# Norm statistics without the epsilon seed matmul, and a reordered tail of the PEER value product that interleaves the last tiles, the gathered part and the squares

A Trainium2 kernel in Tile, reviewed for correctness before it was run.

## The reference

~~~python
import jax, jax.numpy as jnp
from jax import lax
import numpy as np
D_MODEL = 1024
BATCH = 1
SEQ = 256
DEPTH = 2
HEAD_DIM = 64
ROT_DIM = HEAD_DIM // 4
ROPE_THETA = 500000.0
NSA_HEADS = 8
NSA_KV_HEADS = 2
NSA_GROUP = NSA_HEADS // NSA_KV_HEADS
CMP_LEN = 32
CMP_STRIDE = 16
CMP_HID = 2 * HEAD_DIM
SLC_LEN = 64
SLC_TOPN = 16
WIN = 512
MOBA_HEADS = 8
MOBA_BLOCK = 256
MOBA_TOPK = 3
Q_CHUNK = 64
PEER_HEADS = 8
PEER_NKEYS = 128
PEER_EXPERTS = PEER_NKEYS * PEER_NKEYS
PEER_QDIM = 256
PEER_TOPK = 16
PEER_CHUNK = 128
RMS_EPS = 1e-6
NEG = -1e30
SEL_FORCE = 1e4
NSA_Q = NSA_HEADS * HEAD_DIM
NSA_KV = NSA_KV_HEADS * HEAD_DIM
MOBA_W = MOBA_HEADS * HEAD_DIM
IN_COLS = NSA_Q + 6 * NSA_KV + 3 * NSA_HEADS + 3 * MOBA_W + 2 * D_MODEL
kernel_name = "hybrid_nsa_moba_peer_adaln"
def rms_norm(x, g):
    xf = x.astype(jnp.float32)
    y = xf * lax.rsqrt(jnp.mean(xf * xf, axis=-1, keepdims=True) + RMS_EPS)
    return (y * g.astype(jnp.float32)).astype(x.dtype)
def partial_rope(x, pos):
    half = ROT_DIM // 2
    inv = ROPE_THETA ** (-jnp.arange(half, dtype=jnp.float32) / half)
    ang = pos.astype(jnp.float32)[:, None] * inv[None, :]
    cos = jnp.cos(ang)[None, :, None, :].astype(x.dtype)
    sin = jnp.sin(ang)[None, :, None, :].astype(x.dtype)
    x1, x2, rest = x[..., :half], x[..., half:ROT_DIM], x[..., ROT_DIM:]
    return jnp.concatenate([x1 * cos - x2 * sin, x2 * cos + x1 * sin, rest], axis=-1)
def masked_softmax(s, mask):
    s = jnp.where(mask, s.astype(jnp.float32), NEG)
    m = jnp.max(s, axis=-1, keepdims=True)
    p = jnp.where(mask, jnp.exp(s - m), 0.0)
    return p / jnp.maximum(jnp.sum(p, axis=-1, keepdims=True), 1e-30)
def split_cols(x, sizes):
    out, o = [], 0
    for n in sizes:
        out.append(x[..., o:o + n])
        o += n
    return out
def nsa_compress(k, pe, w1, w2):
    b, s = k.shape[:2]
    nc = (s - CMP_LEN) // CMP_STRIDE + 1
    idx = jnp.arange(nc)[:, None] * CMP_STRIDE + jnp.arange(CMP_LEN)[None, :]
    blk = k[:, idx] + pe[None, None, :, None, :]
    blk = jnp.transpose(blk, (0, 1, 3, 2, 4)).reshape(b, nc, NSA_KV_HEADS, CMP_LEN * HEAD_DIM)
    return jax.nn.gelu(blk @ w1) @ w2
def nsa_attention(q_rot, q_raw, kc, vc, ks, vs, kw, vw, gates):
    b, s = q_rot.shape[:2]
    nc = kc.shape[1]
    ns = s // SLC_LEN
    n_sel = min(SLC_TOPN, ns)
    scale = HEAD_DIM ** -0.5
    c_start = jnp.arange(nc) * CMP_STRIDE
    cmp_end = c_start + CMP_LEN - 1
    s_start = jnp.arange(ns) * SLC_LEN
    overlap = jnp.maximum(
        jnp.minimum(c_start[:, None] + CMP_LEN, s_start[None, :] + SLC_LEN)
        - jnp.maximum(c_start[:, None], s_start[None, :]), 0).astype(jnp.float32) / CMP_LEN
    ks_blk = ks.reshape(b, ns, SLC_LEN, NSA_KV_HEADS, HEAD_DIM).transpose(0, 3, 1, 2, 4)
    vs_blk = vs.reshape(b, ns, SLC_LEN, NSA_KV_HEADS, HEAD_DIM).transpose(0, 3, 1, 2, 4)
    kw_pad = jnp.pad(kw, ((0, 0), (WIN, 0), (0, 0), (0, 0)))
    vw_pad = jnp.pad(vw, ((0, 0), (WIN, 0), (0, 0), (0, 0)))
    bi = jnp.arange(b)[:, None, None, None]
    hi = jnp.arange(NSA_KV_HEADS)[None, :, None, None]
    blk_id = jnp.arange(ns)
    def chunk(i):
        s0 = i * Q_CHUNK
        t = s0 + jnp.arange(Q_CHUNK)
        qr = lax.dynamic_slice_in_dim(q_rot, s0, Q_CHUNK, 1).reshape(b, Q_CHUNK, NSA_KV_HEADS, NSA_GROUP, HEAD_DIM)
        qu = lax.dynamic_slice_in_dim(q_raw, s0, Q_CHUNK, 1).reshape(b, Q_CHUNK, NSA_KV_HEADS, NSA_GROUP, HEAD_DIM)
        g = lax.dynamic_slice_in_dim(gates, s0, Q_CHUNK, 1)
        sc = jnp.einsum('bqkgd,bckd->bkgqc', qu, kc).astype(jnp.float32) * scale
        p_c = masked_softmax(sc, cmp_end[None, :] <= t[:, None])
        o_c = jnp.einsum('bkgqc,bckd->bqkgd', p_c.astype(vc.dtype), vc)
        imp = jnp.einsum('bkgqc,cn->bkqn', p_c, overlap)
        cur = t // SLC_LEN
        valid = blk_id[None, :] <= cur[:, None]
        forced = (blk_id[None, :] == 0) | (blk_id[None, :] == cur[:, None]) | (blk_id[None, :] == cur[:, None] - 1)
        score = jnp.where(valid, jnp.where(forced, SEL_FORCE, imp), NEG)
        vals, idx = lax.top_k(score, n_sel)
        ok = vals > NEG * 0.5
        kg = ks_blk[bi, hi, idx]
        vg = vs_blk[bi, hi, idx]
        kpos = idx[..., None] * SLC_LEN + jnp.arange(SLC_LEN)
        smask = (ok[..., None] & (kpos <= t[None, None, :, None, None])).reshape(b, NSA_KV_HEADS, 1, Q_CHUNK, n_sel * SLC_LEN)
        ss = jnp.einsum('bqkgd,bkqnld->bkgqnl', qr, kg).reshape(b, NSA_KV_HEADS, NSA_GROUP, Q_CHUNK, n_sel * SLC_LEN)
        p_s = masked_softmax(ss.astype(jnp.float32) * scale, smask)
        p_s = p_s.reshape(b, NSA_KV_HEADS, NSA_GROUP, Q_CHUNK, n_sel, SLC_LEN).astype(vg.dtype)
        o_s = jnp.einsum('bkgqnl,bkqnld->bqkgd', p_s, vg)
        kwc = lax.dynamic_slice_in_dim(kw_pad, s0, WIN + Q_CHUNK, 1)
        vwc = lax.dynamic_slice_in_dim(vw_pad, s0, WIN + Q_CHUNK, 1)
        wpos = s0 - WIN + jnp.arange(WIN + Q_CHUNK)
        wmask = (wpos[None, :] <= t[:, None]) & (wpos[None, :] > t[:, None] - WIN) & (wpos[None, :] >= 0)
        sw = jnp.einsum('bqkgd,bjkd->bkgqj', qr, kwc).astype(jnp.float32) * scale
        p_w = masked_softmax(sw, wmask)
        o_w = jnp.einsum('bkgqj,bjkd->bqkgd', p_w.astype(vwc.dtype), vwc)
        shp = (b, Q_CHUNK, NSA_HEADS, HEAD_DIM)
        return (g[..., 0:1] * o_c.reshape(shp) + g[..., 1:2] * o_s.reshape(shp) + g[..., 2:3] * o_w.reshape(shp))
    out = lax.map(chunk, jnp.arange(s // Q_CHUNK))
    return jnp.transpose(out, (1, 0, 2, 3, 4)).reshape(b, s, NSA_Q)
def moba_attention(q, k, v):
    b, s = q.shape[:2]
    nb = -(-s // MOBA_BLOCK)
    pad = nb * MOBA_BLOCK - s
    n_top = min(MOBA_TOPK, nb)
    scale = HEAD_DIM ** -0.5
    k_pad = jnp.pad(k, ((0, 0), (0, pad), (0, 0), (0, 0)))
    v_pad = jnp.pad(v, ((0, 0), (0, pad), (0, 0), (0, 0)))
    k_blk = k_pad.reshape(b, nb, MOBA_BLOCK, MOBA_HEADS, HEAD_DIM).transpose(0, 3, 1, 2, 4)
    v_blk = v_pad.reshape(b, nb, MOBA_BLOCK, MOBA_HEADS, HEAD_DIM).transpose(0, 3, 1, 2, 4)
    k_mean = jnp.mean(k_blk.astype(jnp.float32), axis=3)
    bi = jnp.arange(b)[:, None, None, None]
    hi = jnp.arange(MOBA_HEADS)[None, :, None, None]
    def chunk(i):
        s0 = i * Q_CHUNK
        t = s0 + jnp.arange(Q_CHUNK)
        cur = s0 // MOBA_BLOCK
        qc = lax.dynamic_slice_in_dim(q, s0, Q_CHUNK, 1)
        gs = jnp.einsum('bqhd,bhnd->bhqn', qc.astype(jnp.float32), k_mean)
        gs = jnp.where(jnp.arange(nb) < cur, gs, NEG)
        vals, idx = lax.top_k(gs, n_top)
        ok = vals > NEG * 0.5
        kg = k_blk[bi, hi, idx]
        vg = v_blk[bi, hi, idx]
        s_sel = jnp.einsum('bqhd,bhqnld->bhqnl', qc, kg).reshape(b, MOBA_HEADS, Q_CHUNK, n_top * MOBA_BLOCK)
        m_sel = jnp.broadcast_to(ok[..., None], (b, MOBA_HEADS, Q_CHUNK, n_top, MOBA_BLOCK)).reshape(b, MOBA_HEADS, Q_CHUNK, n_top * MOBA_BLOCK)
        k_own = lax.dynamic_slice_in_dim(k_pad, cur * MOBA_BLOCK, MOBA_BLOCK, 1)
        v_own = lax.dynamic_slice_in_dim(v_pad, cur * MOBA_BLOCK, MOBA_BLOCK, 1)
        opos = cur * MOBA_BLOCK + jnp.arange(MOBA_BLOCK)
        s_own = jnp.einsum('bqhd,blhd->bhql', qc, k_own)
        m_own = jnp.broadcast_to(opos[None, :] <= t[:, None], (b, MOBA_HEADS, Q_CHUNK, MOBA_BLOCK))
        scores = jnp.concatenate([s_sel, s_own], axis=-1).astype(jnp.float32) * scale
        p = masked_softmax(scores, jnp.concatenate([m_sel, m_own], axis=-1)).astype(v.dtype)
        p_sel = p[..., :n_top * MOBA_BLOCK].reshape(b, MOBA_HEADS, Q_CHUNK, n_top, MOBA_BLOCK)
        p_own = p[..., n_top * MOBA_BLOCK:]
        return jnp.einsum('bhqnl,bhqnld->bqhd', p_sel, vg) + jnp.einsum('bhql,blhd->bqhd', p_own, v_own)
    out = lax.map(chunk, jnp.arange(s // Q_CHUNK))
    return jnp.transpose(out, (1, 0, 2, 3, 4)).reshape(b, s, MOBA_W)
def token_mixer(h, w_in, cmp_pe, cmp_w1, cmp_w2, w_up_nsa, w_up_moba, w_out):
    b, s, _ = h.shape
    pos = jnp.arange(s, dtype=jnp.int32)
    proj = h @ w_in
    sizes = (NSA_Q, NSA_KV, NSA_KV, NSA_KV, NSA_KV, NSA_KV, NSA_KV, 3 * NSA_HEADS,
             MOBA_W, MOBA_W, MOBA_W, D_MODEL, D_MODEL)
    nq, kc, vc, ks, vs, kw, vw, ng, mq, mk, mv, gn, gm = split_cols(proj, sizes)
    nq = nq.reshape(b, s, NSA_HEADS, HEAD_DIM)
    kvh = lambda z: z.reshape(b, s, NSA_KV_HEADS, HEAD_DIM)
    mh = lambda z: z.reshape(b, s, MOBA_HEADS, HEAD_DIM)
    kc = nsa_compress(kvh(kc), cmp_pe[0], cmp_w1[0], cmp_w2[0])
    vc = nsa_compress(kvh(vc), cmp_pe[1], cmp_w1[1], cmp_w2[1])
    nsa_gates = jax.nn.sigmoid(ng).reshape(b, s, NSA_HEADS, 3)
    o_nsa = nsa_attention(partial_rope(nq, pos), nq, kc, vc, partial_rope(kvh(ks), pos), kvh(vs),
                          partial_rope(kvh(kw), pos), kvh(vw), nsa_gates)
    o_moba = moba_attention(partial_rope(mh(mq), pos), partial_rope(mh(mk), pos), mh(mv))
    y = jax.nn.sigmoid(gn) * (o_nsa @ w_up_nsa) + jax.nn.sigmoid(gm) * (o_moba @ w_up_moba)
    return y @ w_out
def peer_ffn(h, wq, k1, k2, u, v):
    b, s, d = h.shape
    half = PEER_QDIM // 2
    tokens = h.reshape(-1, PEER_CHUNK, d)
    def chunk(ht):
        q = (ht @ wq).reshape(PEER_CHUNK, PEER_HEADS, 2, half)
        s1 = jnp.einsum('thd,nd->thn', q[:, :, 0], k1).astype(jnp.float32)
        s2 = jnp.einsum('thd,nd->thn', q[:, :, 1], k2).astype(jnp.float32)
        v1, i1 = lax.top_k(s1, PEER_TOPK)
        v2, i2 = lax.top_k(s2, PEER_TOPK)
        cand = (v1[..., :, None] + v2[..., None, :]).reshape(PEER_CHUNK, PEER_HEADS, PEER_TOPK * PEER_TOPK)
        vals, ci = lax.top_k(cand, PEER_TOPK)
        e = (jnp.take_along_axis(i1, ci // PEER_TOPK, axis=-1) * PEER_NKEYS
             + jnp.take_along_axis(i2, ci % PEER_TOPK, axis=-1))
        gate = jax.nn.softmax(vals, axis=-1).astype(ht.dtype)
        act = jax.nn.gelu(jnp.einsum('td,thkd->thk', ht, u[e]))
        return jnp.einsum('thk,thkd->td', gate * act, v[e])
    return lax.map(chunk, tokens).reshape(b, s, d)
def setup_inputs(seed: int = 0) -> dict:
    key = jax.random.key(seed)
    ks = jax.random.split(key, 20)
    nrm = lambda k, shape, sc: jax.random.normal(k, shape, jnp.float32) * sc
    D = D_MODEL
    return {
        "x": nrm(ks[0], (BATCH, SEQ, D), 1.0),
        "c": nrm(ks[1], (BATCH, D), 1.0),
        "w_ada": nrm(ks[2], (DEPTH, D, 6 * D), 0.5 * D ** -0.5),
        "b_ada": nrm(ks[3], (DEPTH, 6 * D), 0.02),
        "g_attn": 1.0 + nrm(ks[4], (DEPTH, D), 0.02),
        "g_ffn": 1.0 + nrm(ks[5], (DEPTH, D), 0.02),
        "w_in": nrm(ks[6], (DEPTH, D, IN_COLS), D ** -0.5),
        "cmp_pe": nrm(ks[7], (DEPTH, 2, CMP_LEN, HEAD_DIM), 0.1),
        "cmp_w1": nrm(ks[8], (DEPTH, 2, CMP_LEN * HEAD_DIM, CMP_HID), (CMP_LEN * HEAD_DIM) ** -0.5),
        "cmp_w2": nrm(ks[9], (DEPTH, 2, CMP_HID, HEAD_DIM), CMP_HID ** -0.5),
        "w_up_nsa": nrm(ks[10], (DEPTH, NSA_Q, D), NSA_Q ** -0.5),
        "w_up_moba": nrm(ks[11], (DEPTH, MOBA_W, D), MOBA_W ** -0.5),
        "w_out": nrm(ks[12], (DEPTH, D, D), D ** -0.5),
        "peer_wq": nrm(ks[13], (DEPTH, D, PEER_HEADS * PEER_QDIM), D ** -0.5),
        "peer_k1": nrm(ks[14], (DEPTH, PEER_NKEYS, PEER_QDIM // 2), (PEER_QDIM // 2) ** -0.5),
        "peer_k2": nrm(ks[15], (DEPTH, PEER_NKEYS, PEER_QDIM // 2), (PEER_QDIM // 2) ** -0.5),
        "peer_u": nrm(ks[16], (DEPTH, PEER_EXPERTS, D), D ** -0.5),
        "peer_v": nrm(ks[17], (DEPTH, PEER_EXPERTS, D), PEER_HEADS ** -0.5),
        "g_final": 1.0 + nrm(ks[18], (D,), 0.02),
    }
def reference(x, c, w_ada, b_ada, g_attn, g_ffn, w_in, cmp_pe, cmp_w1, cmp_w2, w_up_nsa, w_up_moba,
              w_out, peer_wq, peer_k1, peer_k2, peer_u, peer_v, g_final):
    sc_c = jax.nn.silu(c)
    for l in range(DEPTH):
        mod = sc_c @ w_ada[l] + b_ada[l]
        sh1, sc1, ga1, sh2, sc2, ga2 = jnp.split(mod, 6, axis=-1)
        h = rms_norm(x, g_attn[l]) * (1.0 + sc1[:, None, :]) + sh1[:, None, :]
        x = x + ga1[:, None, :] * token_mixer(h, w_in[l], cmp_pe[l], cmp_w1[l], cmp_w2[l],
                                              w_up_nsa[l], w_up_moba[l], w_out[l])
        h = rms_norm(x, g_ffn[l]) * (1.0 + sc2[:, None, :]) + sh2[:, None, :]
        x = x + ga2[:, None, :] * peer_ffn(h, peer_wq[l], peer_k1[l], peer_k2[l], peer_u[l], peer_v[l])
    return rms_norm(x, g_final)
_drawn_inputs = setup_inputs
def setup_inputs(seed=0):
    import zlib
    import numpy as np
    out = dict(_drawn_inputs(seed))
    spreads = {}
    factors = {'b_ada': 2.944, 'g_attn': 8.0, 'g_ffn': 4.499, 'cmp_pe': 6.523, 'g_final': 2.91}
    for name, (base, spread) in spreads.items():
        noise = np.random.default_rng([zlib.crc32(name.encode()), seed]).standard_normal(out[name].shape)
        drawn = base * np.exp(spread * noise) if base else spread * noise
        out[name] = __import__('jax').numpy.asarray(drawn.astype(out[name].dtype))
    for name, factor in factors.items():
        out[name] = (out[name] * factor).astype(out[name].dtype)
    return out
~~~

## The kernel before

This version passed the check below.

Parts that the change does not touch are left out, as marked.

~~~python
from itertools import chain
import numpy as np
import concourse.bacc as bacc
import concourse.bass as bass
import concourse.tile as tile
from concourse import mybir
from concourse.bass_utils import run_bass_kernel_spmd
F32 = mybir.dt.float32
F32R = mybir.dt.float32r
BF16 = mybir.dt.bfloat16
I32 = mybir.dt.int32
U32 = mybir.dt.uint32
AF = mybir.ActivationFunctionType
OP = mybir.AluOpType
AX = mybir.AxisListType
PSUM = bass.MemoryType.PSUM
D = 1024
SEQ = 256
DEPTH = 2
KC = 8
NT = 2
EPS = 1e-6
NEG = -1e30
SCALE = 0.125
NI = 128
PARTS = ((64, 2), (32, 4))
NG = sum(n for n, _ in PARTS)
ND = SEQ - NG
LOTS = NG
WIDE = 24576
NEXP = 128 * 128
W1 = 13
W2 = 8
UNIT = 1024
PIECES = 10
DEEP = 8
MD = 0
OD = 0
SD = (0, 1, 2)
QROW = 99
ROOMS = 14
AHEAD = QROW - (ROOMS * UNIT + ND - 1) // ND
F0 = 1
PAT = [(0, 2, 1), *[(1, 2, 1)] * 6]
FETCH_PACE = (0.8, 0.8)
SLACK = 1.5
BIAS = 1.2
T_Q = 2.7
T_U = 2.2
PLAN = "PDDD"
NOH = 4
ND_ = 3
NGB = 4
GE = 6
GP = 4
HAND = 9
CUTS = {NI - 6: 1, NI - 3: 2, NI - 2: 3}
V_PACE = (1.25, 8, 0.74)
BG = (1, 0.7)
N0 = 2
C01 = 0
C23 = 1
TH = 4
TL = 3
W4 = 4
CT = 2
SQ = 3
LATE = 0.3
U_W1 = 0
U_CMP = 4
U_KV = 8
U_NQ = 12
U_MQ = 16
U_MK = 20
U_MV = 24
U_GATE = 28
U_UP = 44
U_OUT = 52
U_WQ = 60
U_END = 76
C_ID, C_MASK, C_IOTA, C_COS, C_SIN, C_MC, C_M01, C_SELP, C_SELR, C_I50, C_STK, C_END = np.cumsum(
    [0, 128, 128, 128, 32, 32, 32, 32, 2, 8, 50, NG]).tolist()
V_C = 0
V_L = 8
V_LN = 48 + 8 + 8 + 32
V_GF = V_L + DEPTH * V_LN
V_END = V_GF + 8
S_W2K, S_W2V, S_K1, S_K2, S_NG, S_END = np.cumsum([0, 128, 64, 128, 128, 192]).tolist()
CAND_N = [16 // (a + 1) for a in range(8)]
CAND_OFF = np.cumsum([0] + CAND_N).tolist()
NCAND = CAND_OFF[-1] + 8
def ring_tiles():
    rooms = [*range(ROOMS), *[None] * DEEP]
    last, out = {}, {}
    for n in range(NI):
        while rooms and rooms[0] is not None and n > AHEAD + rooms[0] * UNIT // ND:
            rooms.pop(0)
        b = rooms.pop(0)
        rooms.append(b)
        if b is not None:
            out[n] = (b, last.get(b, -1))
            last[b] = n
    return out
class Build:
    def __init__(self, nc, tc, ctx, a, out):
        self.nc, self.tc, self.a, self.out = nc, tc, a, out
        pool = lambda name, bufs, **k: ctx.enter_context(tc.tile_pool(name=name, bufs=bufs, **k))
        self.cp = pool("const", 1)
        self.big = pool("big", 1)
        self.st = pool("stream", 1)
        self.wk = pool("work", 2)
        self.ps = pool("psum", 8, space=PSUM)
    def bank(self, dt=F32):
        return self.ps.tile([128, 512], dt, name="bank", tag="bank")
    def wide(self):
        return self.big.tile([128, WIDE], F32, name="wide", tag="wide", bufs=1)
    def side(self, dt):
        return self.big.tile([128, 8 * UNIT], dt, name="side", tag="side", bufs=1)
    def load_consts(self):
        nc, cp = self.nc, self.cp
        self.xT = cp.tile([128, KC, SEQ], F32, name="xT")
        self.vec = cp.tile([128, V_END], F32, name="vec")
        self.cst = cp.tile([128, C_END], F32, name="cst")
        self.mod = [cp.tile([128, 48], F32, name=f"mod{l}") for l in range(DEPTH)]
        self.small = [None] * DEPTH
        self.ones = cp.tile([128, 128], F32, name="ones")
        nc.gpsimd.memset(self.ones, 1.0)
        self.epst = cp.tile([128, 1], F32, name="epst")
        nc.gpsimd.memset(self.epst, EPS)
        self.epsd = cp.tile([1, 128], F32, name="epsd")
        nc.gpsimd.memset(self.epsd, EPS * D)
        self.bg = iter(())
        self.subs, self.put_off = [], False
        self.ss = None
        nc.sync.dma_start(self.vec, self.a["vec"])
        nc.sync.dma_start(self.cst, self.a["cst"])
        c = self.vec[:, V_C:V_C + 8]
        e = cp.tile([128, 8], F32, name="silu_e")
        nc.scalar.activation(e, c, AF.Exp, scale=-1.0)
        nc.vector.tensor_scalar(e, e, 1.0, None, op0=OP.add)
        nc.vector.reciprocal(e, e)
        self.sc = cp.tile([128, 8], F32, name="silu_c")
        nc.vector.tensor_mul(self.sc, c, e)
        self.load_sqrt()
        self.ident = self.cst[:, C_ID:C_ID + 128]
        self.iota = self.cst[:, C_IOTA:C_IOTA + 128]
        self.stack = self.cst[:, C_STK:C_STK + NG]
        nc.sync.dma_start(self.xT, self.a["xT"].rearrange("p (k t) -> p k t", k=KC))
        room = self.side(F32)
        self.begin = self.ada_steps(0, (1, 0), [room[:, i * UNIT:(i + 1) * UNIT] for i in range(8)], True)
        self.prepare(0)
        self.next[0](4, -1, most=0)
        next(self.begin)()
        self.S = self.layout_mixer(0)
        for s in self.silu_c():
            s()
        for k in range(KC):
            self.sum_sq(k)()
        for n in range(N0):
            next(self.begin)()
        self.rms_rstd()
        self.identb = cp.tile([128, 128], BF16, name="identb")
        nc.gpsimd.tensor_copy(self.identb, self.ident)
        self.iotab = cp.tile([1, 128], BF16, name="iotab")
        nc.gpsimd.tensor_copy(self.iotab, self.iota[0:1])
        w = 4 * ND_
        self.stepb = cp.tile([128, 128], BF16, name="stepb")
        nc.gpsimd.memset(self.stepb[:, :w], 0.0)
        nc.gpsimd.tensor_sub(self.stepb[:, w:], self.identb[:, w:], self.identb[:, :128 - w])
        self.onesb = cp.tile([1, 128], BF16, name="onesb")
        nc.gpsimd.memset(self.onesb, 1.0)
        self.maskb = cp.tile([128, 256], BF16, name="maskb")
        nc.gpsimd.memset(self.maskb[:, :128], 0.0)
        nc.gpsimd.tensor_copy(self.maskb[:, 128:], self.cst[:, C_MASK:C_MASK + 128])
    def first_norm(self):
        want = self.next[0]
        nc, m, v = self.nc, self.mod[0], self.vec[:, V_L:]
        def before(k, part):
# ... lines 179 to 185 left out
            elif part == 1:
                if 2 * k + 1 >= N0:
                    next(self.begin)()
                nc.vector.tensor_scalar(gs[:, k:k + 1], m[:, 8 + k:9 + k], v[:, 8 + k:9 + k], 1.0, op0=OP.add, op1=OP.add)
                nc.vector.tensor_add(m[:, k:k + 1], m[:, k:k + 1], v[:, k:k + 1])
                nc.vector.tensor_mul(gs[:, k:k + 1], gs[:, k:k + 1], v[:, 48 + k:49 + k])
        gs = self.wk.tile([128, 8], F32, name="gs", tag="gs")
        self.norm_mod(0, 0, before, gs)
        self.load_small(0)
    def silu_c(self):
        nc = self.nc
        ds = {}
        def diag(h):
            ds[h] = []
            for j in range(4):
                if j % 2 == 0:
                    x = self.wk.tile([128, SEQ], F32, name="diag", tag="t2", bufs=3)
                ds[h].append(x[:, j % 2 * 128:j % 2 * 128 + 128])
                nc.vector.tensor_scalar(ds[h][j], self.ident, self.sc[:, 4 * h + j:4 * h + j + 1], None, op0=OP.mult)
        def spread(h):
            p = self.bank()
            for j in range(4):
                nc.tensor.matmul(p[:, j * 128:(j + 1) * 128], self.ones, ds[h][j], start=True, stop=True)
            nc.scalar.activation(self.S["silu"][:, h * 512:(h + 1) * 512], p, AF.Copy)
        for h in range(2):
            yield lambda h=h: diag(h)
            yield lambda h=h: spread(h)
    def load_sqrt(self):
        t = self.wk.tile([128, 1], F32, name="early", tag="early")
        self.nc.scalar.activation(t, self.epst, AF.Abs_reciprocal_sqrt)
    def ada_steps(self, l, parts, bufs, mixed=False):
        nc = self.nc
        todo = [s * 8 + j for s in parts for j in range(8)]
        if mixed:
            todo = [s * 8 + j for j in range(8) for s in parts]
        buf = lambda n: bufs[n % len(bufs)]
        def load(n):
            if n < len(todo):
                nc.sync.dma_start(buf(n), self.a["w_ada"][l, todo[n]])
        def step(n):
            u = todo[n]
            nc.vector.scalar_tensor_tensor(buf(n), buf(n), 1.0, self.S["silu"], op0=OP.mult, op1=OP.mult,
                                           accum_out=self.mod[l][:, u:u + 1])
            load(n + len(bufs))
            if u % 8 == 7 and not mixed:
                b = V_L + l * V_LN
                m = self.mod[l][:, u - 7:u + 1]
                nc.vector.tensor_add(m, m, self.vec[:, b + u - 7:b + u + 1])
        def first():
            for n in range(len(bufs)):
                load(n)
        yield first
        for n in range(len(todo)):
            yield lambda n=n: step(n)
    def tick(self):
        self.due += self.bg_pace
        if self.due >= 1:
            self.due -= 1
            s = next(self.bg, None)
            if s is not None:
                s()
    def sum_sq(self, k, lo=0, hi=SEQ, sq=None):
        if sq is None:
            sq = self.wk.tile([128, SEQ], F32, name="sq", tag="t2", bufs=3)[:, :hi - lo]
        self.nc.scalar.activation(sq, self.xT[:, k, lo:hi], AF.Square)
        return lambda: self.sum_chunk(sq, lo, hi, k)
    def sum_chunk(self, sq, lo, hi, k):
        if self.ss is None:
            self.ss = self.bank()
            self.nc.tensor.matmul(self.ss[:, :SEQ], self.epsd, self.ones[0:1, 0:1].to_broadcast([1, SEQ]), start=True,
                                  stop=False, skip_group_check=True)
        self.nc.tensor.matmul(self.ss[:, lo:hi], self.ones, sq, start=False, stop=k == KC - 1, skip_group_check=True)
    def busy(self, n):
        p = self.bank()
        for _ in range(n):
            self.nc.tensor.matmul(p, self.identb, self.maskb[:, None, :].to_broadcast([128, 2, 256]), start=True,
                                  stop=True)
    def rms_rstd(self, fill=0):
        nc = self.nc
        p, self.ss = self.ss[:, :SEQ], None
        r = self.rstd = self.wk.tile([128, SEQ], F32, name="rstd", tag="rstd", bufs=1)
        q = self.wk.tile([128, SEQ], F32, name="rms", tag="t2", bufs=3)
        nc.scalar.activation(r, p, AF.Abs_reciprocal_sqrt, scale=1.0 / D)
        nc.vector.tensor_mul(q, r, r)
        nc.vector.scalar_tensor_tensor(q, q, -0.5 / D, p, op0=OP.mult, op1=OP.mult)
        nc.vector.scalar_tensor_tensor(r, q, 1.5, r, op0=OP.add, op1=OP.mult)
        self.busy(fill)
    def norm_scale(self, l, which):
        g = self.vec[:, V_L + l * V_LN + 48 + 8 * which:][:, :8]
        self.gs = self.wk.tile([128, 8], F32, name="gs", tag="gs")
        self.nc.vector.scalar_tensor_tensor(self.gs, self.mod[l][:, 24 * which + 8:24 * which + 16], 1.0, g, op0=OP.add,
                                            op1=OP.mult)
    def norm_mod(self, l, which, before=None, gs=None):
        nc = self.nc
        m = self.mod[l][:, 24 * which:24 * which + 24]
        if not before:
            gs = self.gs
        hHL = [self.st.tile([128, KC // 2, 2, SEQ], F32R, name="hHL", tag="h", bufs=2) for _ in range(2)]
        self.h = [hHL[k // 4][:, k % 4] for k in range(KC)]
        if which:
            self.norm_whole(gs, m)
            return
        hs = {}
        by_pool = range(KC) if before else ()
        for k in range(KC + 1):
            if k < KC:
                if before and not k:
                    before(0, 0)
                    before(0, 1)
                if before and k + 1 < KC:
                    before(k + 1, 0)
                h = hs[k] = self.wk.tile([128, SEQ], F32, name="h", tag="t2", bufs=3)
                nc.vector.scalar_tensor_tensor(h, self.xT[:, k], gs[:, k:k + 1], self.rstd, op0=OP.mult, op1=OP.mult)
                if before and k + 1 < KC:
                    before(k + 1, 1)
                nc.scalar.activation(self.h[k][:, 0], h, AF.Identity, bias=m[:, k:k + 1])
                if k in by_pool:
                    nc.scalar.activation(h, h, AF.Identity, bias=m[:, k:k + 1])
                    nc.gpsimd.tensor_sub(self.h[k][:, 1], h, self.h[k][:, 0].bitcast(F32))
            if k and k - 1 not in by_pool:
                nc.vector.scalar_tensor_tensor(self.h[k - 1][:, 1], hs.pop(k - 1), m[:, k - 1:k],
                                               self.h[k - 1][:, 0].bitcast(F32), op0=OP.add, op1=OP.subtract)
    def norm_whole(self, gs, m):
        nc = self.nc
        self.whole = self.st.tile([128, KC, SEQ], F32, name="whole", tag="whole", bufs=1)
        for k in range(KC + 1):
            if k < KC:
                h = self.wk.tile([128, SEQ], F32, name="h", tag="t2", bufs=3)
                nc.vector.scalar_tensor_tensor(h, self.xT[:, k], gs[:, k:k + 1], self.rstd, op0=OP.mult, op1=OP.mult)
                nc.scalar.activation(self.h[k][:, 0], h, AF.Identity, bias=m[:, k:k + 1])
                nc.scalar.activation(self.whole[:, k], h, AF.Identity, bias=m[:, k:k + 1])
            if k:
                nc.vector.tensor_sub(self.h[k - 1][:, 1], self.whole[:, k - 1], self.h[k - 1][:, 0].bitcast(F32))
    def piece(self, dt):
        return self.st.tile([128, UNIT], dt, name="piece", tag="piece", bufs=PIECES)
    def raw(self):
        return self.piece(F32)
    def feed(self, srcs, early, plain=(), elsewhere=(), vec_share=lambda i: i % 2):
# ... lines 324 to 328 left out
        def load(until, most):
            while nxt[0] < len(srcs) and (len(loaded) < most or nxt[0] <= until):
                i = nxt[0]
                nxt[0] += 1
                if i not in raws and i not in elsewhere:
                    raws[i] = self.raw()[:, :width[i]]
                    nc.sync.dma_start(raws[i], srcs[i])
                    loaded.add(i)
        def cut(i, pool):
            if i >= len(srcs) or i in Hs or i in plain:
# ... lines 339 to 341 left out
            nc.scalar.activation(Hs[i], raws[i], AF.Copy)
            eng = nc.gpsimd if pool or vec_share(i) else nc.vector
            self.subs.append(lambda: eng.tensor_sub(Ls[i], raws[i], Hs[i].bitcast(F32)))
            loaded.discard(i)
            if not self.put_off:
                self.flush()
        def want(i, ahead=2, pool=False, most=PIECES - 6):
            self.flush()
            loaded.difference_update([j for j in loaded if j < i])
            load(i + ahead, most)
            for j in range(i, i + ahead + 1):
                cut(j, pool)
                if j == i:
                    self.flush()
            return raws[i] if i in plain else (Hs.get(i), Ls.get(i))
        return want
    def flush(self):
        while self.subs:
            self.subs.pop(0)()
    def mm3(self, out, l, r, start, stop):
        mm = self.nc.tensor.matmul
        mm(out, l[0], r[0], start=start, stop=False, skip_group_check=True)
        mm(out, l[0], r[1], start=False, stop=False, skip_group_check=True)
        mm(out, l[1], r[0], start=False, stop=stop, skip_group_check=True)
    def proj_T(self, out, w, rhs=None, nk=KC, low_last=False):
        if low_last:
            for n, (a, b) in enumerate([(0, 0), (0, 1), (1, 0)]):
                for k in range(KC):
                    self.nc.tensor.matmul(out, w[a][:, k], self.h[k][:, b], start=n == 0 and k == 0,
                                          stop=n == 2 and k == KC - 1, skip_group_check=True)
            return
        for k in range(nk):
            r = (self.h[k][:, 0], self.h[k][:, 1]) if rhs is None else [x[:, k] for x in rhs]
            self.mm3(out, [x[:, k] for x in w], r, k == 0, k == nk - 1)
    def proj_many(self, outs, ws):
# ... lines 377 to 385 left out
    def rope(self, src, t, n):
# ... lines 387 to 389 left out
        A, B = self.S["rope"]()
        bc = lambda x: x[:, None, :].to_broadcast([128, n, x.shape[-1]])
        nc.vector.tensor_mul(A[:, :n], src[:, :, 0:16], bc(cos))
        nc.vector.tensor_mul(B[:, :n, 0:8], src[:, :, 8:16], bc(sin[:, 0:8]))
        nc.vector.tensor_mul(B[:, :n, 8:16], src[:, :, 0:8], bc(sin[:, 8:16]))
        return A, B
    def flip4(self, src):
        p = self.bank()
        for j in range(4):
            self.nc.tensor.transpose(p[:, j * 128:(j + 1) * 128], src[:, j * 128:(j + 1) * 128], self.ident)
        return p.rearrange("p (j t) -> p j t", j=4)
    def put4(self, dst, p):
        nc = self.nc
        if len(dst.shape) == 4:
            nc.scalar.activation(dst[:64, 0], p[:64], AF.Copy)
            nc.vector.tensor_copy(dst[64:, 1], p[64:])
        else:
            nc.scalar.activation(dst, p, AF.Copy)
    def layout_mixer(self, l):
        nc, S = self.nc, {}
# ... lines 410 to 430 left out
        S["B"] = take(sB, 1024).rearrange("p (a m g c) -> p a m g c", a=2, m=16, g=2)
        nc.gpsimd.memset(S["B"], 0.0)
        for x in (S["kT"], S["mkT"]):
            nc.gpsimd.memset(x[:64, 1], 0.0)
            nc.gpsimd.memset(x[64:, 0], 0.0)
        S["vM"] = v3(take(sB, 1024), 2)
        S["VBD"] = v3(take(sB, 512), 8)
# ... lines 438 to 444 left out
        P = [take(sW, 1536) for _ in range(2)]
# ... lines 446 to 452 left out
    def softmax(self, sc, gates):
        nc, wk = self.nc, self.wk
        s0, s1 = sc
        mx = wk.tile([128, 2, 4], F32, name="mx", tag="mx")
        sm = wk.tile([128, 2, 4], F32, name="sm", tag="sm")
# ... lines 458 to 463 left out
        P = self.S["P"]()
# ... lines 465 to 511 left out
    def values(self, hbs, tail=None):
        mm = lambda o, l, r, st, sp: self.nc.tensor.matmul(o, l, r, start=st, stop=sp, skip_group_check=True)
        PT = self.S["PT"]
# ... lines 515 to 523 left out
    def layer_stream(self, l):
        W = self.a["W"][l]
# ... lines 526 to 533 left out
    def token_mixer(self, l, want, pos):
        nc, wk = self.nc, self.wk
        S = self.S
# ... lines 537 to 614 left out
        cmx = wk.tile([128, NT, 8], F32, name="cmx", tag="cmx", bufs=1)
# ... lines 616 to 637 left out
        def ng_unit():
# ... lines 639 to 648 left out
            def put():
                g = wk.tile([128, 48], F32, name="gates", tag="gates", bufs=1)
# ... lines 651 to 676 left out
        def keys(ps):
            jobs = []
            for t in range(NT):
                kd = S["qk"]().rearrange("p (h e d) -> p h e d", h=4, e=2)
                src = ps[t][:, :256].rearrange("p (h d) -> p h d", h=4)
                A, B = self.rope(src, t, 4)
# ... lines 683 to 688 left out
        def heads(raw_dst, rot_dst):
            def done(ps):
                jobs = []
                for t in range(NT):
                    src = ps[t].rearrange("p (h d) -> p h d", h=8)
                    x = S["qk"]().rearrange("p (h d) -> p h d", h=8)
                    A, B = self.rope(src, t, 8)
# ... lines 696 to 805 left out
        ga = wk.tile([128, 8], F32, name="ga", tag="ga")
# ... lines 807 to 836 left out
        def out_put(j, p):
            def add():
                nc.vector.scalar_tensor_tensor(self.xT[:, j], p[:, :SEQ], ga[:, j:j + 1], self.xT[:, j],
                                               op0=OP.mult, op1=OP.add)
# ... lines 841 to 869 left out
    def topk_steps(self, l, qT, Q, t, halves):
# ... lines 871 to 904 left out
        def scores(n):
# ... lines 906 to 911 left out
            return p
        def build(tab, dst, a0, hs):
            for a in range(a0, a0 + 4):
                n = CAND_N[a]
# ... lines 916 to 939 left out
        def gate_norm():
            s = wk.tile([128, 8], F32, name="gsum", tag="gsum")
# ... lines 942 to 1006 left out
        INF = 1e9
# ... lines 1008 to 1109 left out
    def peer(self, l, want, pos, early, then):
        nc, wk = self.nc, self.wk
        G, flat = self.side(F32), self.wide()
        A = flat[:, :NI * ND].rearrange("p (i t) -> p i t", i=NI)
        Q = flat[:, QROW * ND:NI * ND]
        qT = flat[:, NI * ND:NI * ND + 4096].rearrange("p (j t) -> p j t", j=16)
        tab = wk.tile([128, 2 * ND + 128 + 3 * LOTS], F32, name="routes", tag="routes", bufs=1)
# ... lines 1117 to 1129 left out
        END = (0.0, None, None)
        def head(x):
            if x not in heads:
                heads[x] = next(x, None)
            return heads[x]
        def route(force=False):
            for r in routes:
                s = head(r)
                if s is not None:
# ... lines 1139 to 1145 left out
                    if not self.coded[1]:
                        return False
            return False
        def finish():
            while route(True):
                pass
            assert all(self.routed)
        def gather():
            s = head(gathers)
            if s is None or not s[0]():
                return False
            del heads[gathers]
            self.dve(1.2)
            s[1]()
            return True
        def fill(pace, most):
            if self.rows:
                credit[0] = min(credit[0] + pace, 3.0)
            while self.tv < self.now + most:
                if credit[0] > 0 and gather():
                    credit[0] -= 1
                elif not route():
                    break
        v = lambda x: x.rearrange("p (k n) -> p k n", k=KC)
        tiles = ring_tiles()
        ring = [flat[:, AHEAD * ND + n * UNIT:AHEAD * ND + (n + 1) * UNIT] for n in range(ROOMS)]
        u0 = pos["u"]
        last = []
        for j in range(16):
            self.now += T_Q
            w = [v(x) for x in want(pos[U_WQ + j], 1 if j == 1 else 2)]
            p = self.bank()
            if j == 0:
                two = (p, w)
            elif j == 1:
                self.proj_many([two[0][:, :SEQ], p[:, :SEQ]], [two[1], w])
                last.append(lambda p=two[0]: nc.scalar.activation(qT[:, 0], p[:, :SEQ], AF.Copy))
                self.q_done = -1
            else:
                self.proj_T(p[:, :SEQ], w, low_last=j == 2)
            while last:
                last.pop()()
                self.q_done += 1
            if j:
                last.append(lambda p=p, j=j: nc.scalar.activation(qT[:, j], p[:, :SEQ], AF.Copy))
            for n in range(j * ROOMS // 16, (j + 1) * ROOMS // 16):
                early[u0 + n] = ring[n]
                nc.sync.dma_start(ring[n], self.a["uT"][l, n])
            fill(FETCH_PACE[0], SLACK)
        last.pop()()
        self.q_done = 16
        more = [self.st.tile([128, 2, UNIT], F32, name="rows", tag="h", bufs=2) for _ in range(2)]
        gathers = self.gather_steps(l, G, [more[n // 2][:, n % 2] for n in range(4)])
        head(gathers)
        self.pump()
        dst = lambda i: A[:, i]
        ps = {}
        def differences(tb):
# ... lines 1204 to 1206 left out
            if fresh:
                nc.tensor.matmul(v, self.onesb, self.iotab[:, None, :].to_broadcast([1, 4, 128]), start=True, stop=False,
                                 skip_group_check=True)
            sel = (self.identb if fresh else self.stepb)[:, t % 128:t % 128 + 4, None]
            nc.tensor.matmul(v, self.low[:, t // 128], sel.to_broadcast([128, 4, 128]), start=False, stop=True,
                             skip_group_check=True)
        def begin(tb):
            if tb >= nb:
# ... lines 1215 to 1217 left out
        def one_hots(tb, more=True):
            o1, o2 = ohs[tb % NOH][:, 0:4], ohs[tb % NOH][:, 4:8].rearrange("p a n -> p (a n)")
            if more:
                begin(tb + 1)
            nc.scalar.activation(o2, o2, AF.Relu, bias=1.0, scale=-1.0)
            for j in range(4):
                t = tb * 4 + j
                first, gate = self.slots[:, 0, t:t + 1], self.slots[:, 1, t:t + 1]
                eng = nc.gpsimd if PLAN[j] == "P" else nc.vector
                eng.tensor_scalar(o1[:, j], self.iota, first, gate, op0=OP.is_equal, op1=OP.mult)
            return o1, ohs[tb % NOH][:, 4:8]
        def spread_gates(tb):
            o1, o2 = oh.pop(0)
            p = gates[tb % NGB].rearrange("p (i t) -> p i t", t=4)
            for j in range(4):
                nc.tensor.matmul(p[:, :, j], o2[:, j], o1[:, j], start=True, stop=True, skip_group_check=True)
            return p
        nb = ND // 4
        for i in range(NI + 1):
            if i == NI - 1:
                diffs = [self.bank() for _ in range(ND_)]
                for n in range(ND_):
                    differences(n)
            if i == NI:
                ohs = [self.piece(F32).rearrange("p (a n) -> p a n", a=8) for _ in range(NOH)]
                gates = [self.bank() for _ in range(NGB)]
                begin(0)
                begin(1)
                oh = [one_hots(n, False) for n in range(2)]
            if i:
                nc.scalar.activation(dst(i - 1), ps.pop(i - 1)[:, :ND], AF.Gelu_apprx_tanh)
            if i < NI:
                self.now += T_U
                if i == QROW:
                    finish()
                w = v(want(u0 + i, most=DEEP))
                for n, (b, after) in tiles.items():
                    if after >= 0 and after + 1 == i:
                        early[u0 + n] = ring[b]
                        nc.sync.dma_start(ring[b], self.a["uT"][l, n])
                p = ps[i] = self.bank()
                for k in range(KC):
                    nc.tensor.matmul(p[:, :ND], w[:, k], self.whole[:, k, :ND], start=(k == 0), stop=(k == KC - 1))
                fill(FETCH_PACE[0], SLACK)
                if i == NI - 1:
                    while self.weighed < 2 and gather():
                        pass
                    head(gathers)
                    self.pump()
            else:
                first = spread_gates(0)
        vsrc = [self.a["v"][(l * NI + i) * 128:(l * NI + i + 1) * 128] for i in range(NI)]
        ahead = {}
        spare = self.whole.rearrange("p k t -> p (k t)")
        seen = wk.tile([128, 1], F32, name="seen", tag="seen", bufs=1)
        want = self.feed(vsrc, ahead, range(NI))
        begin(2)
        differences(3)
        for tb in range(nb):
            n = tb + NOH - 2
            if n < nb:
                oh.append(one_hots(n))
            if n + 2 < nb:
                differences(n + 2)
            if tb == 2:
                want(0, -1, most=PIECES - NOH)
                for n in range(4):
                    i = PIECES - NOH + n
                    ahead[i] = flat[:, NI * ND + n * UNIT:NI * ND + (n + 1) * UNIT]
                    nc.sync.dma_start(ahead[i], vsrc[i])
                for n in range(2):
                    i = PIECES - NOH + 4 + n
                    ahead[i] = spare[:, n * UNIT:(n + 1) * UNIT]
                    nc.sync.dma_start(ahead[i], vsrc[i])
                self.pump()
            p = spread_gates(tb) if tb else first
            w = A[:, :, tb * 4:tb * 4 + 4]
            nc.vector.tensor_tensor(out=w, in0=w, in1=p, op=OP.mult)
        banks = [self.bank() for _ in range(4)]
        acc = [banks[k // 2][:, (k % 2) * SEQ:(k % 2) * SEQ + ND] for k in range(KC)]
        gate = self.mod[l][:, 40:48]
        squares = G[:, :KC * NG].rearrange("p (k t) -> p k t", k=KC)
        def add(k, lo, hi, x):
            nc.vector.scalar_tensor_tensor(self.xT[:, k, lo:hi], x, gate[:, k:k + 1], self.xT[:, k, lo:hi], op0=OP.mult,
                                           op1=OP.add)
        def gathered_part():
            at, col = SEQ, 0
            for a, (n, _) in enumerate(PARTS):
                p = self.bank()
                at -= n
                for k in range(KC):
                    nc.tensor.matmul(p[:, k * n:(k + 1) * n], self.gacc[a][:, k * 128:(k + 1) * 128],
                                     self.stack[:, col:col + n], start=True, stop=True, skip_group_check=True)
                for k in range(KC):
                    add(k, at, at + n, p[:, k * n:(k + 1) * n])
                col += n
            nc.scalar.activation(squares, self.xT[:, :, ND:], AF.Square)
        for i in range(NI):
            if i == NI - HAND:
                then([*[flat[:, NI * ND + n * UNIT:][:, :UNIT] for n in range(4)],
                      *[spare[:, n * UNIT:(n + 1) * UNIT] for n in range(2)]])
            if l + 1 < DEPTH and i in CUTS:
                self.next[0](0, CUTS[i], most=0)
            r = want(i, most=DEEP if i < NI - 8 else 4)
            for k in range(KC):
                nc.tensor.matmul(acc[k], r[:, k * 128:(k + 1) * 128], dst(i), start=i == 0 and k % 2 == 0, stop=i == NI - 1,
                                 skip_group_check=True)
            credit[0] = min(credit[0] + V_PACE[0 if i < V_PACE[1] else 2], 2.0)
            if credit[0] > 0 and head(gathers) is not None and V_PACE[1] <= i < NI - 9:
                nc.vector.tensor_copy(seen, ahead[max(ahead)][:, 0:1])
            while credit[0] > 0 and gather():
                credit[0] -= 1
            if i == NI - GE:
                while gather():
                    pass
            if i == NI - GP:
                gathered_part()
            if i == NI - 2:
                for k in range(KC):
                    self.sum_chunk(squares[:, k], ND, SEQ, k)
            if i == NI - SQ:
                self.load_sqrt()
        sums = []
        for k in range(KC):
            add(k, 0, ND, acc[k])
            sums.append(self.sum_sq(k, 0, ND, G[:, UNIT + k * ND:UNIT + (k + 1) * ND]))
            if k:
                sums.pop(0)()
        while sums:
            sums.pop(0)()
        if l + 1 < DEPTH:
            self.S = self.layout_mixer(l + 1)
        if l + 1 < DEPTH:
            self.norm_scale(l + 1, 0)
        self.rms_rstd(W2)
    def final(self):
        nc = self.nc
        y = self.side(F32)[:, :2048].rearrange("p (k t) -> p k t", k=KC)
        for k in range(KC):
            nc.vector.scalar_tensor_tensor(y[:, k], self.xT[:, k], self.vec[:, V_GF + k:V_GF + k + 1], self.rstd,
                                           op0=OP.mult, op1=OP.mult)
            if k % 2:
                nc.sync.dma_start(self.out[:, (k - 1) * SEQ:(k + 1) * SEQ], y[:, k - 1:k + 1].rearrange("p k t -> p (k t)"))
    def run(self):
        with self.tc.manual_schedule():
            self.load_consts()
            for l in range(DEPTH):
                self.layer(l)
            self.final()
    def prepare(self, l, rooms=()):
        if l == DEPTH:
            return
        self.small[l] = self.wk.tile([128, S_NG], F32, name="small", tag="small", bufs=1)
        self.tv = self.tp = self.now = 0.0
        self.next = self.layer_stream(l)
        for n, r in enumerate(rooms):
            self.next[2][n] = r[:, :self.next[3][n].shape[-1]]
            self.nc.sync.dma_start(self.next[2][n], self.next[3][n])
        if l:
            self.load_small(l)
    def load_small(self, l):
        self.nc.sync.dma_start(self.small[l], self.a["small"][l, :, :S_NG])
    def layer(self, l):
# ... lines 1381 to 1388 left out
        if l:
            self.norm_mod(l, 0)
        else:
            self.first_norm()
        self.token_mixer(l, want, pos)
        self.put_off = True
        want(pos[U_WQ])
        self.put_off = False
        self.norm_mod(l, 1)
        self.flush()
# ... lines 1399 to 1423 left out
def layout(x, c, w_ada, b_ada, g_attn, g_ffn, w_in, cmp_pe, cmp_w1, cmp_w2, w_up_nsa, w_up_moba, w_out, peer_wq,
# ... lines 1425 to 1427 left out
    for l in range(DEPTH):
        vec += [col(b_ada[l]), col(g_attn[l]), col(g_ffn[l])]
        vec += [cmp_pe[l, kv].reshape(16, 128).T for kv in range(2)]
    vec.append(col(g_final))
    chunkT = lambda w: w.reshape(-1, 128, w.shape[1] // 128, 128).transpose(2, 1, 0, 3).reshape(w.shape[1] // 128, 128, -1)
    units, small = [], []
    for l in range(DEPTH):
# ... lines 1435 to 1441 left out
        u += [tok(np.concatenate([ks, kw, vs, vw], 1)), tok(nq), tok(mq), tok(mk), tok(mv)]
        u.append(chunkT(np.concatenate([gn, gm], 1)))
        up = np.concatenate([chunkT(w_up_nsa[l]), chunkT(w_up_moba[l])], 2)
        u += [up, chunkT(w_out[l]), chunkT(peer_wq[l])]
        units.append(np.concatenate(u, 0))
        small.append(np.concatenate([cmp_w2[l, 0], cmp_w2[l, 0], cmp_w2[l, 1], peer_k1[l].T, peer_k2[l].T,
                                     ng.reshape(8, 128, 24).transpose(1, 0, 2).reshape(128, 192)], 1))
    uT = peer_u.reshape(DEPTH, NI, 128, KC, 128).transpose(0, 1, 4, 3, 2).reshape(DEPTH, NI, 128, D)
    xT = x[0].T.reshape(KC, 128, SEQ).transpose(1, 0, 2).reshape(128, KC * SEQ)
    rows = lambda z: z.reshape(DEPTH * NEXP, D)
# ... lines 1452 to 1454 left out
def kernel(x, c, w_ada, b_ada, g_attn, g_ffn, w_in, cmp_pe, cmp_w1, cmp_w2, w_up_nsa, w_up_moba, w_out, peer_wq,
           peer_k1, peer_k2, peer_u, peer_v, g_final):
    from contextlib import ExitStack
    arrs = layout(*[np.asarray(z) for z in (x, c, w_ada, b_ada, g_attn, g_ffn, w_in, cmp_pe, cmp_w1, cmp_w2, w_up_nsa,
                                            w_up_moba, w_out, peer_wq, peer_k1, peer_k2, peer_u, peer_v, g_final)])
    nc = bacc.Bacc("TRN2", target_bir_lowering=False, num_devices=1, dynamic_dma_scratch_size=8192)
    aps = {k: nc.dram_tensor(f"in_{k}_dram", v.shape, mybir.dt.from_np(v.dtype), kind="ExternalInput").ap()
           for k, v in arrs.items()}
    out = nc.dram_tensor("out_0_dram", (128, KC * SEQ), F32, kind="ExternalOutput").ap()
# ... lines 1464 to 1469 left out
~~~

## The change

The change shortens the end of each PEER layer. The last two value tiles are held back and multiplied one output chunk at a time, so residual adds and squares for early chunks overlap the products of later ones. The gathered tokens' contribution and their sums of squares move into that loop, after chunks 1 and 4. The norm also loses its epsilon seed matmul: the first sum-of-squares matmul opens the PSUM group, and epsilon enters through the activation's bias and the Newton step.

~~~diff
--- before.py
+++ after.py
@@ -51,9 +51,10 @@
 NOH = 4
 ND_ = 3
 NGB = 4
 GE = 6
-GP = 4
+TAIL = 2
+GP = (1, 4)
 HAND = 9
 CUTS = {NI - 6: 1, NI - 3: 2, NI - 2: 3}
 V_PACE = (1.25, 8, 0.74)
 BG = (1, 0.7)
@@ -126,10 +127,8 @@
         self.ones = cp.tile([128, 128], F32, name="ones")
         nc.gpsimd.memset(self.ones, 1.0)
         self.epst = cp.tile([128, 1], F32, name="epst")
         nc.gpsimd.memset(self.epst, EPS)
-        self.epsd = cp.tile([1, 128], F32, name="epsd")
-        nc.gpsimd.memset(self.epsd, EPS * D)
         self.bg = iter(())
         self.subs, self.put_off = [], False
         self.ss = None
         nc.sync.dma_start(self.vec, self.a["vec"])
@@ -250,12 +249,12 @@
         self.nc.scalar.activation(sq, self.xT[:, k, lo:hi], AF.Square)
         return lambda: self.sum_chunk(sq, lo, hi, k)
     def sum_chunk(self, sq, lo, hi, k):
         if self.ss is None:
-            self.ss = self.bank()
-            self.nc.tensor.matmul(self.ss[:, :SEQ], self.epsd, self.ones[0:1, 0:1].to_broadcast([1, SEQ]), start=True,
-                                  stop=False, skip_group_check=True)
-        self.nc.tensor.matmul(self.ss[:, lo:hi], self.ones, sq, start=False, stop=k == KC - 1, skip_group_check=True)
+            self.ss, start = self.bank(), True
+        else:
+            start = False
+        self.nc.tensor.matmul(self.ss[:, lo:hi], self.ones, sq, start=start, stop=k == KC - 1, skip_group_check=True)
     def busy(self, n):
         p = self.bank()
         for _ in range(n):
             self.nc.tensor.matmul(p, self.identb, self.maskb[:, None, :].to_broadcast([128, 2, 256]), start=True,
@@ -264,13 +263,14 @@
         nc = self.nc
         p, self.ss = self.ss[:, :SEQ], None
         r = self.rstd = self.wk.tile([128, SEQ], F32, name="rstd", tag="rstd", bufs=1)
         q = self.wk.tile([128, SEQ], F32, name="rms", tag="t2", bufs=3)
-        nc.scalar.activation(r, p, AF.Abs_reciprocal_sqrt, scale=1.0 / D)
-        nc.vector.tensor_mul(q, r, r)
-        nc.vector.scalar_tensor_tensor(q, q, -0.5 / D, p, op0=OP.mult, op1=OP.mult)
+        nc.scalar.activation(r, p, AF.Abs_reciprocal_sqrt, bias=self.epst, scale=1.0 / D)
+        nc.vector.scalar_tensor_tensor(q, r, -0.5 / D, r, op0=OP.mult, op1=OP.mult)
+        nc.vector.scalar_tensor_tensor(q, p, EPS * D, q, op0=OP.add, op1=OP.mult)
         nc.vector.scalar_tensor_tensor(r, q, 1.5, r, op0=OP.add, op1=OP.mult)
-        self.busy(fill)
+        if fill:
+            self.busy(fill)
     def norm_scale(self, l, which):
         g = self.vec[:, V_L + l * V_LN + 48 + 8 * which:][:, :8]
         self.gs = self.wk.tile([128, 8], F32, name="gs", tag="gs")
         self.nc.vector.scalar_tensor_tensor(self.gs, self.mod[l][:, 24 * which + 8:24 * which + 16], 1.0, g, op0=OP.add,
@@ -1311,39 +1311,45 @@
                 for k in range(KC):
                     add(k, at, at + n, p[:, k * n:(k + 1) * n])
                 col += n
             nc.scalar.activation(squares, self.xT[:, :, ND:], AF.Square)
+        def product(k, i, r):
+            nc.tensor.matmul(acc[k], r[:, k * 128:(k + 1) * 128], dst(i), start=i == 0 and k % 2 == 0, stop=i == NI - 1,
+                             skip_group_check=True)
+        tail = []
         for i in range(NI):
             if i == NI - HAND:
                 then([*[flat[:, NI * ND + n * UNIT:][:, :UNIT] for n in range(4)],
                       *[spare[:, n * UNIT:(n + 1) * UNIT] for n in range(2)]])
             if l + 1 < DEPTH and i in CUTS:
                 self.next[0](0, CUTS[i], most=0)
             r = want(i, most=DEEP if i < NI - 8 else 4)
-            for k in range(KC):
-                nc.tensor.matmul(acc[k], r[:, k * 128:(k + 1) * 128], dst(i), start=i == 0 and k % 2 == 0, stop=i == NI - 1,
-                                 skip_group_check=True)
+            tail.append((i, r))
+            for k in range(KC if i < NI - TAIL else 0):
+                product(k, *tail.pop() if k == KC - 1 else tail[-1])
             credit[0] = min(credit[0] + V_PACE[0 if i < V_PACE[1] else 2], 2.0)
             if credit[0] > 0 and head(gathers) is not None and V_PACE[1] <= i < NI - 9:
                 nc.vector.tensor_copy(seen, ahead[max(ahead)][:, 0:1])
             while credit[0] > 0 and gather():
                 credit[0] -= 1
             if i == NI - GE:
                 while gather():
                     pass
-            if i == NI - GP:
-                gathered_part()
-            if i == NI - 2:
-                for k in range(KC):
-                    self.sum_chunk(squares[:, k], ND, SEQ, k)
             if i == NI - SQ:
                 self.load_sqrt()
         sums = []
         for k in range(KC):
+            for i, r in tail:
+                product(k, i, r)
             add(k, 0, ND, acc[k])
             sums.append(self.sum_sq(k, 0, ND, G[:, UNIT + k * ND:UNIT + (k + 1) * ND]))
             if k:
                 sums.pop(0)()
+            if k == GP[0]:
+                gathered_part()
+            if k == GP[1]:
+                for j in range(KC):
+                    self.sum_chunk(squares[:, j], ND, SEQ, j)
         while sums:
             sums.pop(0)()
         if l + 1 < DEPTH:
             self.S = self.layout_mixer(l + 1)
~~~

## The check

The check is the build for the chip, then a run in the instruction-level simulator with its race detector on. The run must end, and the outputs must be finite and agree with the reference within bounds. The ways it can end:

A. it passes
B. a data race: two accesses to the same memory (SBUF, PSUM or DRAM) that nothing orders, a PSUM bank conflict among them
C. a semaphore race: a wait that different increments can meet, or an increment or clear that is not ordered with a wait and can change what the wait sees
D. deadlock or hang: instructions wait on each other for ever, whether the build finds the cycle, the simulator stops, or the run times out
E. NaN or inf turns up in an output or on the way
F. wrong values: finite, but they differ from the reference by more than the check allows
G. a read of memory that was never written or still holds another tile's data, or an access out of bounds
H. the build refuses the kernel: no space, an operand or instruction that the hardware rules do not allow, or a check of the builder such as low-precision accumulation
I. the chip stops the program with an error

## The review, before the run

**Tail bookkeeping.** `tail.append((i, r))` is followed by eight products for `i < 126`, the last of which pops the entry. The star applies to the whole conditional expression, so each call receives `(k, i, r)`. After the loop, `tail` holds tiles 126 and 127. Each `k` then gets both, in order, with `stop` at 127. Every acc[k] still receives 128 terms, and `start` still fires only at `i == 0` on even `k`.

**Piece slots (10).**
- At i=119 the loader holds V119..126; V127 is loaded at i=124.
- If each cut takes an H and an L piece, the cuts take 4 pieces at i=122, 2 at 125 and 2 at 126.
- At the i=126 cut, V126, V127 and eight H/L pieces are live, exactly 10. This needs V125 released, and its products are issued at i=125.
- No visible code takes another piece before the tail products finish, so holding V126/127 longer cannot close a cycle.

**PSUM banks (8).** acc takes 4, ss 1, the gathered part 2 and `busy(W2)` 1. The old order had the same total.

acc[0] and acc[1] share a bank, so product(1) on PE now follows add(0)'s read on DVE. Tile serialises these two accesses to one bank of one tile, so this costs time and is no collision. PE, DVE and ACT all meet chunk 0, chunk 1, the gathered part and chunk 2 in the same order, so there is no circular wait.

**ss accumulation bits.** In the tail the first matmul is chunk 0 on columns 0..159 with `start=True`. It clears the written bits of the whole bank on all four quadrants, as the Trainium skill's PSUM page says. The squares at `k == GP[1]` write columns 160..255 with `start=False`: j=0 finds clear bits and overwrites, and later ones add. Odd acc chunks already rely on this rule. Chunk 0 is popped at k=1, well before k=4, so a later start cannot wipe the squares. `rms_rstd` resets `self.ss`.

**rms_rstd.** The seed is rsqrt(p/D + eps) through `bias=self.epst`, a [128,1] fp32 tile set to EPS. Then q = -0.5/D·r², q = (p + EPS·D)·q and r = (q + 1.5)·r, which is the right Newton step. Only one input is in PSUM. The visible uses of `epsd` are gone. Rounding moves by about an ulp; a flipped top-k near-tie is possible but unlikely to matter.

**xT.** Dense adds touch columns 0..159 and gathered adds 160..255. `squares` is issued after the gathered adds. The sqrt table load stays at i=125, after gathering ends at i=122.

**A and next-layer rooms.** Delayed products read A rows 126 and 127, which end at column 20480. Four of the six rooms passed to `then` lie from there on; the other two are in `spare`. `layout_mixer` is still called after all of this, and the wide and side tiles are released only after their last reads.

**Least trusted: scratch inside G.** Squares use `G[:, :768]` and dense squares use `G[:, 1024 + k*160:]`. Formerly every read of `self.gacc` came before either write. Now `sum_sq` for k=0 and k=1 writes G columns 1024..1343 before `gathered_part()` reads `gacc`.

The allocation of `gacc` is left out. Wide, side, pieces, h, whole and xT take 96+32+40+16+8+8 = 200 KiB per partition, so two extra 4 KiB accumulators are probably slices of G. If one sits in G's second unit, its first 320 columns are overwritten and its part of the last 96 tokens goes wrong in chunks 0 to 2. Tile would faithfully order that wrong program. If `gacc` sits in unit 0 or in units 2 to 7, the new order is safe: unit 0 is overwritten only after its reads, and unit 2 only from k=6. This cannot be closed from the shown lines, but only one of eight units is harmful.

Chances: A 0.77, B 0.03, C 0.01, D 0.03, E 0.01, F 0.11, G 0.02, H 0.02, I 0.00.

Forecast: A.

## The result

The version passed the check. It also gave the right result on a Trainium2 chip.

## An earlier try

An earlier version of this change deadlocked:

~~~text
DeadlockException: Deadlock detected!
Tile wide_7890 (needed by I-7891, InstMemset from kernel.py::432) is waiting for a slot of tag 'wide' (without tag= or offset=, a tile's tag is its name) of pool 'big' (bufs=1); all of that tag's slots are held by wide_2692.
Tile piece_7786 (needed by I-7788, InstActivation from kernel.py::342) is waiting for a slot of tag 'piece' (without tag= or offset=, a tile's tag is its name) of pool 'stream' (bufs=10); all of that tag's slots are held by piece_7694, piece_7706, piece_7724, piece_7753, piece_7754, piece_7757, piece_7758, piece_7778, piece_7780, piece_7781.
If the tiles on a line above must be live at the same time, raise bufs= for their tag or give some of them another tag.
  line 1470, in kernel: with tile.TileContext(nc) as tc, ExitStack() as ctx:
~~~

From that version to this one:

~~~diff
--- before.py
+++ after.py
@@ -46,19 +46,19 @@
 SLACK = 1.5
 BIAS = 1.2
 T_Q = 2.7
 T_U = 2.2
 PLAN = "PDDD"
 NOH = 4
 ND_ = 3
 NGB = 4
 GE = 6
-TAIL = 4
+TAIL = 2
 GP = (1, 4)
 HAND = 9
 CUTS = {NI - 6: 1, NI - 3: 2, NI - 2: 3}
 V_PACE = (1.25, 8, 0.74)
 BG = (1, 0.7)
 N0 = 2
 C01 = 0
 C23 = 1
 TH = 4
~~~

## Which parts matter

Each of these was run through the same check:

- the change without its part at lines 130 to 257 (from `self.epsd = cp.tile([1, 128], F32, name="epsd")`) of the kernel before: passed the check

## Why

**Piece slots: what the earlier try decides.** The tag "piece" of the pool "stream" has ten slots (`PIECES = 10`). The earlier try differed only in `TAIL = 4`. It stopped in `nc.scalar.activation(Hs[i], raws[i], AF.Copy)` of `cut`, with all ten slots held.

The count below takes each cut to need an H and an L piece. The allocating lines are left out, but ten holders fit that reading. The next layer's raw units need no piece here, since `prepare` puts the first six into rooms.

- `want` at trip 119, with `most=DEEP`, has value tiles up to 126 loaded. Tile 127 follows at trip 124, when `most` is 4 and three are loaded.
- `CUTS = {NI - 6: 1, NI - 3: 2, NI - 2: 3}` cuts units 0 and 1 at trip 122, unit 2 at trip 125 and unit 3 at trip 126: 4, 6, then 8 pieces.
- With a tail of four, value tiles 124 to 127 stay live past the loop. After trip 125 that makes 4 + 6 = 10, so the cut of unit 3 at trip 126 asks for an eleventh.

In code order the waiter comes first: the cut stands in trip 126 of layer 0. The value tiles' last reads come later, in `for i, r in tail:` after the loop. PE seems able to run ahead to them, but at `k == 1` the call `sums.pop(0)()` needs the ACT square of chunk 0. That square stands behind the stuck copy in ACT's order. PE therefore does not reach the remaining products, and no value tile is released. That ACT keeps code order here is inferred from `manual_schedule()`.

The line about `wide` is a consequence. The memset at line 432, in `layout_mixer`, stands after the tail and needs the tile that the tail products still read through `dst(i)`.

With `TAIL = 2`, value tile 125 has its products inside trip 125, before the cut of trip 126. Live then are tiles 126 and 127 plus eight halves: exactly ten. By the same count `TAIL = 3` needs eleven (not run).

**Accumulation in acc.** `tail.pop() if k == KC - 1 else tail[-1]` gives all eight chunks the same tile and drops it on the eighth. Each chunk later takes tiles 126 and 127 in order. `start` still fires only at `i == 0` on even `k`.

**The bank of sums.** `self.ss, start = self.bank(), True` ties the clearing to the first matmul into the bank, whoever issues it. In the tail that is dense chunk 0, issued at `k == 1`. The first of the squares at `k == GP[1]` then finds clear bits on columns 160 to 255 and overwrites, and the other seven add. Had the flag been `k == 0` for each range, the squares' first matmul would have cleared the bits of the running dense sums (not run).

**Epsilon.** The Newton step uses `p + EPS*D` and matches the `bias=self.epst` seed. The run that kept `epsd` and the old `sum_chunk` counted epsilon twice, since the new `rms_rstd` stayed, and it passed. Either way of opening the bank works, and this check does not resolve one epsilon more or less.

**Scratch in G.** `sum_sq` now writes G columns 1024 to 1343 before `gathered_part()` reads `gacc`. Where `gacc` lives is left out, so no line shown closes this. The right result is evidence against a harmful overlap.

**Not settled.** No run shows how much time was saved, or whether other values of `GP` would hold.

## On a chip

The result states that this version was also right on a Trainium2 chip, so correctness there rests on that run. The Trainium skill, "ScalarE: Activation LUTs", says the engine evaluates fitted cubics and tells readers to measure accuracy. Timing on the chip is not shown.

## The review in hindsight

The forecast was right. The deciding step was the slot count: "At the i=126 cut, V126, V127 and eight H/L pieces are live, exactly 10. This needs V125 released, and its products are issued at i=125." That is the boundary the earlier try fell over, with tiles 124 to 127 held instead of two. The review also made its assumption explicit with "If each cut takes an H and an L piece", and the ten holders in the tool message fit it.

Its account of the sums' bank and of the Newton step holds. The run with the old seed matmul kept adds that the check does not distinguish one epsilon from two.

It gave the least trust to the scratch inside G because `gacc` is allocated in left-out lines. That was fair, and the result speaks against the harmful placement. One place with no slack in the visible code was the piece pool: by the review's own figures, one more held tile needs an eleventh slot. It could have said so beside the count.

## What to carry to other kernels

When a change holds the last tiles of a loop past its end, recount the pool's slots at every later allocation that stands before the delayed reads, including prefetch for the next phase. Here two delayed tiles fitted ten slots exactly and four did not. Also check whether the delayed reads wait on an engine that the blocked allocation has stopped. When a seeding matmul is removed, check that the first matmul into the bank carries the start flag, whichever column range comes first, that it writes every quadrant the later matmuls write, and that no later start falls into the bank while sums in it are open, because start clears the written bits of the whole bank on the quadrants it writes.
